# Fewer column-layout chunks and a retimed output schedule in a matmul plus batch-norm kernel

A Trainium2 kernel in Tile, reviewed for correctness before it was run.

## The reference

~~~python
import numpy as np
def setup_inputs():
    batch, m, k, n = 16, 512, 1024, 768
    return {
        "x": np.random.randn(batch, m, k).astype(np.float32),
        "weight": np.random.randn(k, n).astype(np.float32),
        "gamma": np.ones(n, dtype=np.float32),
        "beta": np.zeros(n, dtype=np.float32),
        "eps": np.float32(1e-5),
    }
def reference(x: np.ndarray, weight: np.ndarray, gamma: np.ndarray,
              beta: np.ndarray, eps: float) -> np.ndarray:
    y = np.matmul(x, weight)
    mean = np.mean(y, axis=(0, 1), keepdims=True)
    var = np.var(y, axis=(0, 1), keepdims=True)
    y_norm = (y - mean) / np.sqrt(var + eps)
    return (gamma * y_norm + beta).astype(np.float32)
import numpy as _np_drawn
_drawn = setup_inputs
def setup_inputs():
    _np_drawn.random.seed(243028848)
    return _drawn()
~~~

## The kernel before

This version passed the check below.

~~~python
from contextlib import ExitStack
import concourse.bass as bass
import concourse.tile as tile
from concourse import bass_utils, mybir
from concourse.masks import make_identity
from concourse._compat import with_exitstack
@with_exitstack
def kernel_body(
    ctx: ExitStack,
    tc: tile.TileContext,
    x: bass.AP,
    weight: bass.AP,
    gamma: bass.AP,
    beta: bass.AP,
    eps: float,
    out: bass.AP,
):
    nc = tc.nc
    f32 = mybir.dt.float32
    bf16 = mybir.dt.bfloat16
    AF = mybir.ActivationFunctionType
    ALU = mybir.AluOpType
    B, M0, K = x.shape
    Kw, N = weight.shape
    assert K == Kw
    M = B * M0
    P = 128
    NT = N // P
    KQ = K // 4
    CH = 512
    RT = CH // P
    C = M // CH
    QR = 256
    QPC = CH // QR
    JW = KQ // 64
    WAKE = 30
    FILL = 8
    EARLY = 5
    SHORT = 2
    GA = 3
    COLS = (0, 5, 10, 15)
    NA = GA * P
    PAD = 29
    WIDE = 7
    HELD = 1
    GY = 3
    x_flat = x.flatten_outer_dims()
    out_flat = out.flatten_outer_dims()
    singles = ctx.enter_context(tc.tile_pool(name="singles", bufs=1))
    xtpool = ctx.enter_context(tc.tile_pool(name="xtpool", bufs=C - EARLY))
    ypool = ctx.enter_context(tc.tile_pool(name="ypool", bufs=C + (NT - GA) * 2 + 1))
    sqpool = ctx.enter_context(tc.tile_pool(name="sqpool", bufs=4))
    psum = ctx.enter_context(tc.tile_pool(name="psum", bufs=8, space=bass.MemoryType.PSUM))
    last = {}
    def seq(bi):
        ins = bi.ins
        prev = last.get(ins.engine)
        if prev is not None:
            tc.add_manual_dep(
                ins, prev,
                mybir.DependencyInfo(mybir.DependencyClass.NoSync, mybir.DependencyReason.DATA),
                reason="order",
            )
        last[ins.engine] = ins.name
        return bi
    RING = 3 * CH // 32 * KQ // 2
    gamma_sb = singles.tile([P, NT], f32)
    beta_sb = singles.tile([P, NT], f32)
    scale = singles.tile([P, NT], f32)
    shift = singles.tile([P, NT], f32)
    ident = singles.tile([P, P], bf16)
    ring = singles.tile([P, RING], f32)
    w_sb = singles.tile([P, JW, 2, N], bf16)
    eps_sb = singles.tile([P, 1], f32)
    seq(nc.vector.memset(eps_sb, float(eps)))
    idle_sb = sqpool.tile([P, CH], bf16, tag="sq")
    seq(nc.vector.memset(idle_sb, 0.0))
    ones = singles.tile([P, P], f32)
    seq(nc.vector.memset(ones, 1.0 / M))
    full = singles.tile([P, P], f32)
    seq(nc.vector.memset(full, 1.0))
    sum1 = singles.tile([P, NA], f32)
    sum2 = singles.tile([P, NA], f32)
    sum3 = singles.tile([P, NA], f32)
    for acc in (sum1, sum2, sum3):
        seq(nc.vector.memset(acc, 0.0))
    stats = singles.tile([P, GA * len(COLS) + (NT - GA) * C + PAD, 6], f32)
    ngamma = singles.tile([P, NT], f32)
    nscale = singles.tile([P, 1], f32)
    fin = singles.tile([P, 21], f32)
    msq = singles.tile([P, GA], f32)
    mv = singles.tile([P, NT, 2], f32)
    std = singles.tile([P, NT], f32)
    tmp = singles.tile([P, NT], f32)
    rstd = singles.tile([P, 1], f32)
    warm = singles.tile([P, 1], f32)
    seq(nc.scalar.activation(warm, eps_sb, AF.Sqrt))
    xs, xT, py, ygrp, yrow, ops, ost, aff = {}, {}, {}, {}, {}, {}, {}, {}
    turns = []
    head = [0]
    def piece(words):
        if head[0] + words > RING:
            head[0] = 0
        head[0] += words
        return ring[:, head[0] - words:head[0]]
    def load_affine():
        seq(nc.vector.memset(gamma_sb, 0.0))
        seq(nc.vector.memset(beta_sb, 0.0))
        for nt in range(NT):
            seq(nc.sync.dma_start(gamma_sb[:, nt:nt + 1], gamma[nt * P:(nt + 1) * P, None]))
            seq(nc.sync.dma_start(beta_sb[:, nt:nt + 1], beta[nt * P:(nt + 1) * P, None]))
    def load_w(jw, jw1):
        rows = weight.rearrange("(i jw c e) n -> i c jw (e n)", i=4, jw=JW, e=2)
        dst = w_sb.rearrange("p jw e n -> p jw (e n)")
        for i in range(4):
            seq(nc.gpsimd.dma_start(dst[32 * i:32 * i + 32, jw:jw1], rows[i, :, jw:jw1]))
    def wake(count):
        idle_ps = psum.tile([P, CH], f32, tag="b")
        for _ in range(count):
            seq(nc.tensor.matmul(idle_ps, idle_sb[:, 0:P], idle_sb, start=True, stop=True))
    def load_x(m0, rows):
        x_bf = piece(rows // 32 * KQ // 2).bitcast(bf16).rearrange("p (t k) -> p t k", k=KQ)
        xs[m0] = x_bf
        src = x_flat[m0:m0 + rows].rearrange("(t r) k -> r t k", r=32)
        for i in range(4):
            seq(nc.gpsimd.dma_start(x_bf[32 * i:32 * i + 32], src[:, :, KQ * i:KQ * (i + 1)]))
    def turn_x(m0, t0, jw0=0, jw1=JW):
        c, half = divmod((m0 + 32 * t0) // QR, QPC)
        if c not in xT:
            xT_sb = xtpool.tile([P, JW, CH, 2], bf16, tag="xT")
            xT[c] = xT_sb
        src = xs[m0][:, t0:t0 + QR // 32].rearrange("p t k -> p (t k)").bitcast(f32)
        src = src.rearrange("p (t jw c) -> p t jw c", jw=JW, c=32)
        dst = xT[c].rearrange("p jw m e -> p (jw m e)").bitcast(f32)
        dst = dst.rearrange("p (jw q t r) -> p q t jw r", jw=JW, q=QPC, r=32)
        seq(nc.vector.transpose(dst[:, half, :, jw0:jw1], src[:, :, jw0:jw1]))
    def bank(key):
        if key not in py:
            y_ps = psum.tile([P, CH], f32, tag="b")
            py[key] = y_ps
        return py[key]
    def mm_rows(c, s, jws=range(JW)):
        y_ps = bank(("row", c, s))[:, 0:NA]
        for jw in jws:
            for e in range(2):
                seq(nc.tensor.matmul(
                    y_ps, xT[c][:, jw, s * P:(s + 1) * P, e], w_sb[:, jw, e, 0:NA],
                    start=(jw == 0 and e == 0), stop=(jw == JW - 1 and e == 1),
                    skip_group_check=True,
                ))
    def mm(nt, c, jws=range(JW), q0=0, q1=QPC):
        y_ps = bank((nt, c))[:, q0 * QR:q1 * QR]
        for jw in jws:
            for e in range(2):
                seq(nc.tensor.matmul(
                    y_ps, w_sb[:, jw, e, nt * P:(nt + 1) * P], xT[c][:, jw, q0 * QR:q1 * QR, e],
                    start=(jw == 0 and e == 0 and q0 == 0), stop=(jw == JW - 1 and e == 1),
                    skip_group_check=True,
                ))
                if turns:
                    turn_one()
    def square(c, s):
        sq_sb = sqpool.tile([P, NA], f32, tag="sq")
        py["sq", c, s] = sq_sb
        seq(nc.scalar.activation(sq_sb, py["row", c, s][:, 0:NA], AF.Square))
    def add_squares(c, s):
        eng, acc = (nc.vector, sum3) if s == RT - 1 and c < C - 3 else (nc.gpsimd, sum2)
        seq(eng.tensor_add(acc, acc, py.pop(("sq", c, s))))
    def add_rows(c, s):
        seq(nc.vector.tensor_add(sum1, py["row", c, s][:, 0:NA], sum1))
    def keep_rows(c, s):
        if c not in yrow:
            y_sb = ypool.tile([P, RT, NA], bf16, tag="y")
            yrow[c] = y_sb
        seq(nc.scalar.copy(yrow[c][:, s], py.pop(("row", c, s))[:, 0:NA]))
    def merge_rows():
        seq(nc.gpsimd.tensor_add(sum2, sum2, sum3))
    def sums_rows():
        tot_ps = psum.tile([P, CH], f32, tag="b")
        aff["tot"] = tot_ps
        for i, acc in enumerate((sum1, sum2)):
            for a in range(GA):
                seq(nc.tensor.matmul(
                    tot_ps[:, i * GA + a:i * GA + a + 1], acc[:, a * P:(a + 1) * P], ones[:, 0:1],
                    start=True, stop=True, skip_group_check=True,
                ))
    def affine_rows():
        g = slice(0, GA)
        mean, var = mv[:, g, 0], mv[:, g, 1]
        share = len(COLS) / C
        for nt in range(GA):
            seq(nc.vector.bn_aggr(mv[:, nt, :], stats_of(nt)))
        seq(nc.vector.tensor_mul(msq, mean, mean))
        seq(nc.vector.tensor_add(var, var, msq))
        seq(nc.vector.scalar_tensor_tensor(
            mean, mean, share, aff["tot"][:, 0:GA], op0=ALU.mult, op1=ALU.add))
        seq(nc.vector.tensor_mul(msq, mean, mean))
        seq(nc.vector.scalar_tensor_tensor(
            var, var, share, aff["tot"][:, GA:2 * GA], op0=ALU.mult, op1=ALU.add))
        seq(nc.vector.tensor_sub(var, var, msq))
        seq(nc.vector.tensor_scalar(var, var, 0.0, None, op0=ALU.max))
        seq(nc.scalar.activation(std[:, g], var, AF.Sqrt, bias=eps_sb, scale=1.0))
        seq(nc.vector.tensor_mul(tmp[:, g], mean, gamma_sb[:, g]))
        seq(nc.vector.reciprocal(std[:, g], std[:, g]))
        seq(nc.vector.tensor_mul(scale[:, g], std[:, g], gamma_sb[:, g]))
        diag = piece(2 * NA).rearrange("p (i a n) -> p i a n", i=2, n=P)
        aff["diag"] = diag
        for a in range(GA):
            seq(nc.vector.tensor_scalar(diag[:, 0, a], ident, scale[:, a:a + 1], None, op0=ALU.mult))
        seq(nc.vector.tensor_mul(tmp[:, g], tmp[:, g], std[:, g]))
        seq(nc.vector.tensor_sub(shift[:, g], beta_sb[:, g], tmp[:, g]))
    def shift_diag():
        for a in range(GA):
            seq(nc.vector.tensor_scalar(
                aff["diag"][:, 1, a], ident, shift[:, a:a + 1], None, op0=ALU.mult))
    def spread_rows(i):
        a_ps = psum.tile([P, CH], f32, tag="b")
        aff[i] = a_ps[:, 0:NA]
        if i == 0:
            aff["shift"] = a_ps[:, NA:NA + 1]
        seq(nc.tensor.matmul(aff[i], full, aff["diag"][:, i], start=True, stop=True))
        if i == 1:
            seq(nc.scalar.copy(sum1, aff[i]))
    def norm_rows(c, s):
        if c >= WIDE and s:
            o_sb = ypool.tile([P, 2, NA], f32, tag="y")
        else:
            o_sb = piece(2 * NA).rearrange("p (s n) -> p s n", n=NA)
        ost["row", c, s] = o_sb
        seq(nc.vector.tensor_mul(
            o_sb, yrow[c][:, s:s + 2], aff[0][:, None, :].to_broadcast([P, 2, NA]),
        ))
    def shift_rows(c, s):
        o_sb = ost["row", c, s]
        seq(nc.gpsimd.tensor_add(o_sb, o_sb, sum1[:, None, :].to_broadcast([P, 2, NA])))
    def store_rows(c, s):
        m0 = c * CH + s * P
        seq(nc.sync.dma_start(
            out_flat[m0:m0 + 2 * P, 0:NA].rearrange("(s p) n -> p s n", p=P),
            ost.pop(("row", c, s)),
        ))
    def y(nt, c):
        key, i = ((nt, c // GY), c % GY) if nt >= GA else ((0, c), nt)
        if key not in ygrp:
            y_sb = ypool.tile([P, GY, CH], bf16, tag="y")
            ygrp[key] = y_sb
        return ygrp[key][:, i]
    def stats_of(nt):
        if nt < GA:
            return stats[:, nt * len(COLS):(nt + 1) * len(COLS)]
        return stats[:, GA * len(COLS) + (nt - GA) * C:GA * len(COLS) + (nt - GA + 1) * C]
    def bn(nt, c):
        if (nt, c) == (NT - 1, C - 2):
            seq(nc.vector.bn_stats(fin[:, 3:9], py[nt, c]))
            return
        i = c if nt >= GA else COLS.index(c)
        seq(nc.vector.bn_stats(stats_of(nt)[:, i, :], py[nt, c]))
    def sum_up():
        seq(nc.vector.memset(fin[:, 0:1], float((C - 2) * CH)))
        seq(nc.vector.bn_aggr(fin[:, 1:3], stats_of(NT - 1)[:, 0:C - 2]))
        seq(nc.vector.tensor_scalar(
            fin[:, 2:3], fin[:, 2:3], float((C - 2) * CH), None, op0=ALU.mult))
    def mm_half(q):
        y_ps = psum.tile([P, CH], f32, tag="b")
        py["half", q] = y_ps[:, 0:QR]
        for jw in range(JW):
            for e in range(2):
                seq(nc.tensor.matmul(
                    y_ps[:, 0:QR], w_sb[:, jw, e, (NT - 1) * P:NT * P],
                    xT[C - 1][:, jw, q * QR:(q + 1) * QR, e],
                    start=(jw == 0 and e == 0), stop=(jw == JW - 1 and e == 1),
                ))
    def bn_half(q):
        seq(nc.vector.bn_stats(fin[:, 9 + 6 * q:15 + 6 * q], py["half", q]))
    def keep_half(q):
        seq(nc.scalar.copy(y(NT - 1, C - 1)[:, q * QR:(q + 1) * QR], py.pop(("half", q))))
    def keep(nt, c):
        seq(nc.scalar.copy(y(nt, c), py.pop((nt, c))))
    def negate_gamma():
        seq(nc.vector.tensor_scalar(ngamma, gamma_sb, -1.0, None, op0=ALU.mult))
    def finish_var(nt):
        one = slice(nt, nt + 1)
        seq(nc.vector.bn_aggr(mv[:, nt, :], stats_of(nt)))
        seq(nc.scalar.activation(std[:, one], mv[:, nt, 1:2], AF.Sqrt, bias=eps_sb, scale=1.0))
        seq(nc.vector.reciprocal(rstd, std[:, one]))
    def finish_affine(nt):
        one = slice(nt, nt + 1)
        seq(nc.scalar.activation(nscale, rstd, AF.Identity, scale=ngamma[:, one]))
        seq(nc.scalar.activation(scale[:, one], rstd, AF.Identity, scale=gamma_sb[:, one]))
        seq(nc.scalar.activation(
            shift[:, one], mv[:, nt, 0:1], AF.Identity, bias=beta_sb[:, one], scale=nscale))
    def finish(nt):
        one = slice(nt, nt + 1)
        src = stats_of(nt) if nt < NT - 1 else fin
        seq(nc.vector.bn_aggr(mv[:, nt, :], src))
        seq(nc.scalar.activation(std[:, one], mv[:, nt, 1:2], AF.Sqrt, bias=eps_sb, scale=1.0))
        seq(nc.vector.scalar_tensor_tensor(
            tmp[:, one], mv[:, nt, 0:1], -1.0, gamma_sb[:, one], op0=ALU.mult, op1=ALU.mult,
        ))
        seq(nc.vector.reciprocal(rstd, std[:, one]))
        seq(nc.vector.tensor_mul(scale[:, one], rstd, gamma_sb[:, one]))
        seq(nc.vector.scalar_tensor_tensor(
            shift[:, one], tmp[:, one], rstd, beta_sb[:, one], op0=ALU.mult, op1=ALU.add,
        ))
    def norm(nt, c, eng):
        if eng == "act":
            seq(nc.scalar.activation(
                y(nt, c), y(nt, c), AF.Identity,
                bias=shift[:, nt:nt + 1], scale=scale[:, nt:nt + 1],
            ))
        elif eng == "dve1":
            seq(nc.vector.scalar_tensor_tensor(
                y(nt, c), y(nt, c), scale[:, nt:nt + 1],
                aff["shift"].to_broadcast([P, CH]), op0=ALU.mult, op1=ALU.add,
            ))
        else:
            seq((nc.vector if eng == "dve" else nc.gpsimd).tensor_scalar(
                y(nt, c), y(nt, c), scale[:, nt:nt + 1], shift[:, nt:nt + 1],
                op0=ALU.mult, op1=ALU.add,
            ))
    def shift_to_psum(nt):
        seq(nc.vector.tensor_copy(aff["shift"], shift[:, nt:nt + 1]))
    def norm_half(nt, c, q):
        part = y(nt, c)[:, q * QR:(q + 1) * QR]
        seq(nc.vector.tensor_scalar(
            part, part, scale[:, nt:nt + 1], shift[:, nt:nt + 1], op0=ALU.mult, op1=ALU.add))
    def turn_y(nts, m0, tiles):
        o_ps = psum.tile([P, tiles, len(nts), P], bf16, tag="b")
        ops[nts, m0] = o_ps
        for s in range(tiles):
            c, i = divmod(m0 // P + s, RT)
            for a, nt in enumerate(nts):
                turns.append(((nts, m0), o_ps[:, s, a], y(nt, c)[:, i * P:(i + 1) * P]))
    def turn_one():
        _, dst, src = turns.pop(0)
        seq(nc.tensor.transpose(dst, src, ident))
    def out_copy(nts, m0, eng, late=False):
        while any(k == (nts, m0) for k, _, _ in turns):
            turn_one()
        src = ops.pop((nts, m0)).rearrange("p s a n -> p s (a n)")
        tiles, cols = src.shape[1:]
        if late:
            o_sb = xtpool.tile([P, tiles, cols], f32, tag="xT")
        else:
            o_sb = piece(tiles * cols).rearrange("p (s n) -> p s n", n=cols)
        ost[nts, m0] = o_sb
        if eng == "act":
            seq(nc.scalar.copy(o_sb, src))
        else:
            seq(nc.vector.tensor_copy(o_sb, src))
    def store(nts, m0, tiles):
        seq(nc.sync.dma_start(
            out_flat[m0:m0 + tiles * P, nts[0] * P:(nts[-1] + 1) * P].rearrange(
                "(s p) n -> p s n", p=P),
            ost.pop((nts, m0)),
        ))
    events = []
    def at(t, fn, *args):
        events.append((t, len(events), fn, args))
    Q_US, MM_US, ROW_US = 2.7, 1.75, 1.31
    t = 1.0
    arrive = {}
    order = [("x", 0), ("w", 0, 1), ("x", 1), ("w", 1, 2), ("w", 2, 4)]
    order += [("x", q) for q in range(2, SHORT * QPC)] + [("c", c) for c in range(SHORT, C)]
    for kind, n, *n1 in order:
        if kind == "w":
            at(t, load_w, n, *n1)
            t += 2.1 * (n1[0] - n)
            arrive["w", n] = t + 3.5
            if n1[0] == JW:
                at(t, make_identity, nc, ident)
            continue
        rows = QR if kind == "x" else CH
        m0 = n * rows
        if m0 == M // 2:
            at(t, load_affine)
        at(t if n < SHORT + 2 else t - 2.0, load_x, m0, rows)
        t += Q_US * rows / QR
        for i in range(rows // QR):
            tx = t + 3.2 + 1.3 * i
            if m0 < CH:
                at(tx, turn_x, m0, 0, 0, JW // 2)
                at(tx + 0.1, turn_x, m0, 0, JW // 2, JW)
            else:
                at(tx, turn_x, m0, i * QR // 32)
            for s in range(QR // P):
                arrive[(m0 + i * QR) // P + s] = tx + 1.3
    at(1.0, wake, WAKE)
    pe = 0.0
    def rows_unit(c, s, jws=range(JW), span=ROW_US):
        nonlocal pe
        pe = max(pe, arrive[c * RT + s])
        at(pe, mm_rows, c, s, jws)
        pe += span
        if jws[-1] == JW - 1:
            at(pe + 0.2, square, c, s)
            at(pe + 0.7, add_rows, c, s)
            at(pe + 0.9, add_squares, c, s)
            at(pe + 1.6, keep_rows, c, s)
    def unit(nt, c, span, jws=range(JW)):
        nonlocal pe
        pe = max(pe, arrive[c * RT + RT - 1])
        at(pe, mm, nt, c, jws)
        pe += span
        if jws[-1] == JW - 1:
            at(pe + 0.2, bn, nt, c)
            at(pe + 1.0, keep, nt, c)
    def part(w, q0, q1, jws):
        nonlocal pe
        pe = max(pe, arrive["w", w], arrive[q1 * QR // P - 1])
        for nt in range(NT):
            at(pe, mm, nt, 0, jws, q0, q1)
            pe += MM_US * len(jws) / JW * (q1 - q0) / QPC
    part(0, 0, 1, [0])
    at(pe, wake, FILL)
    part(0, 1, 2, [0])
    part(1, 0, 2, [1])
    pe = max(pe, arrive["w", 2])
    for nt in range(NT):
        unit(nt, 0, MM_US / 2, [2, 3])
    for c in range(1, C):
        if c in COLS:
            for nt in range(GA):
                unit(nt, c, MM_US)
                if c == C - 1 and nt == 1:
                    at(pe, sums_rows)
        else:
            for s in range(RT):
                rows_unit(c, s)
        if c < EARLY:
            for nt in range(GA, NT):
                unit(nt, c, MM_US)
        if c == C - 3:
            at(pe + 2.0, merge_rows)
    S = pe
    at(S - 30.0, negate_gamma)
    at(S + 0.9, affine_rows)
    at(S + 2.4, shift_diag)
    at(S + 4.4, spread_rows, 0)
    at(S + 5.6, spread_rows, 1)
    for nt in range(GA):
        at(S + 5.0, norm, nt, 0, "dve")
    ga = tuple(range(GA))
    tr, tk = S + 4.7, S + 6.3
    for c in range(C):
        if c in COLS:
            for nt in range(GA):
                if c:
                    at(tk - 3.4 + 0.8 * nt, norm, nt, c, "act")
            for s in range(0, RT, 2):
                at(tk + 0.7 * s, turn_y, ga, c * CH + s * P, 2)
                at(tk + 0.7 * s + 1.9, out_copy, ga, c * CH + s * P, "act")
                at(tk + 0.7 * s + 2.7, store, ga, c * CH + s * P, 2)
            tk += 9.6 if c else 7.2
        else:
            for s in range(0, RT, 2):
                at(tr, norm_rows, c, s)
                at(tr + 1.1, shift_rows, c, s)
                at(tr + 3.0, store_rows, c, s)
                tr += 1.85
    def outputs(nt, t0, step):
        if nt == GA:
            at(t0 - 2.3, shift_to_psum, nt)
        for b in range(C // 2):
            tb = t0 + step * b
            if nt == NT - 2 and b >= C // 2 - HELD:
                held.append(b)
                continue
            for i in range(2):
                at(tb - 2.2 + 0.5 * i, norm, nt, 2 * b + i, "dve" if tb > tr + 2.0 else "dve1" if i and nt == GA else "act")
            at(tb, turn_y, (nt,), 2 * b * CH, 2 * RT)
            at(tb + 2.2, out_copy, (nt,), 2 * b * CH, "act")
            at(tb + 2.3, store, (nt,), 2 * b * CH, 2 * RT)
    def held_outputs(nt, t0):
        for i, b in enumerate(held):
            for j in range(2):
                at(t0 - 3.0 + 0.4 * (2 * i + j), norm, nt, 2 * b + j, "dve")
            at(t0 + 0.05, turn_y, (nt,), 2 * b * CH, 2 * RT)
            at(t0 + 0.7 + 0.1 * i, out_copy, (nt,), 2 * b * CH, "act")
            at(t0 + 0.75 + 0.1 * i, store, (nt,), 2 * b * CH, 2 * RT)
    def last_outputs(nt, t0):
        for c in range(C):
            tb = t0 + 0.6 * c
            if c == 0:
                for q in range(QPC):
                    at(tb - 1.2, norm_half, nt, c, q)
                    at(tb, turn_y, (nt,), q * QR, RT // QPC)
                    at(tb + 0.4 + 0.1 * q, out_copy, (nt,), q * QR, "act", True)
                    at(tb + 0.4 + 0.1 * q, store, (nt,), q * QR, RT // QPC)
                continue
            at(tb - 1.2, norm, nt, c, "dve")
            at(tb, turn_y, (nt,), c * CH, RT)
            at(tb + 0.5, out_copy, (nt,), c * CH, "act", True)
            at(tb + 0.6, store, (nt,), c * CH, RT)
    held = []
    halves = [range(JW // 2), range(JW // 2, JW)]
    for nt in range(GA, NT):
        for c in range(EARLY, C):
            if (nt, c) == (NT - 1, C - 1):
                for q in range(QPC):
                    at(pe, mm_half, q)
                    pe += 0.9
                    at(pe + 0.2, bn_half, q)
                    at(pe + (0.4 if q == 0 else 1.0), keep_half, q)
                at(pe - 2.4, sum_up)
                continue
            for jws in halves:
                unit(nt, c, MM_US / 2 + (0.12 if nt == GA else 0.17), jws)
        if nt < NT - 1:
            at(pe + 0.55, finish_var, nt)
            at(pe + 1.6, finish_affine, nt)
        else:
            at(pe + 0.55, finish, nt)
        if nt == GA:
            outputs(nt, S + 37.0, 2.3)
        elif nt < NT - 1:
            outputs(nt, pe + 4.6, 1.85)
        else:
            held_outputs(nt - 1, pe)
            last_outputs(nt, pe + 3.0)
    events.sort(key=lambda e: e[:2])
    for _, _, fn, args in events:
        fn(*args)
_INS = ['x', 'weight', 'gamma', 'beta', 'eps']
_OUTS = [((16, 512, 768), 'float32')]
_NUMBERS = {'eps': 9.999999747378752e-06}
def kernel(**inputs):
    import numpy as _np
    import concourse.bacc as _bacc
    import concourse.tile as _tile
    from concourse import mybir as _mybir
    from concourse.bass_utils import run_bass_kernel_spmd as _run
    nc = _bacc.Bacc("TRN2", target_bir_lowering=False, num_devices=1)
    arrays, args = {}, []
    for name in _INS:
        if name in _NUMBERS:
            args.append(_NUMBERS[name])
            continue
        a = _np.ascontiguousarray(inputs[name])
        if a.dtype.kind in "iu":
            a = a.astype(_np.int64)
        arrays[f"in_{name}_dram"] = a
        args.append(nc.dram_tensor(f"in_{name}_dram", a.shape, _mybir.dt.from_np(a.dtype), kind="ExternalInput").ap())
    for i, (shape, dtype) in enumerate(_OUTS):
        dt = _mybir.dt.from_np(_np.dtype(dtype))
        args.append(nc.dram_tensor(f"out_{i}_dram", shape, dt, kind="ExternalOutput").ap())
    with _tile.TileContext(nc) as tc:
        kernel_body(tc, *args)
    r = _run(nc, [arrays], core_ids=[0])
    got = tuple(r.results[0][f"out_{i}_dram"] for i in range(len(_OUTS)))
    return got[0]
~~~

## The change

The change moves chunks 5 and 10 of the first three column tiles from the transposed layout to the row layout, so only chunks 0 and 15 still need transposing back and rescaling per column. `PAD` grows so that the statistics tile keeps its size. With less transposing to do, the outputs of column tile 3 start much earlier and at a wider step, tile 4's outputs are re-spaced, and the normalisations run a little further ahead of their transposes. Only every second pair now gives one of its normalisations to VectorE with the shift held in PSUM.

~~~diff
--- before.py
+++ after.py
@@ -37,11 +37,11 @@
     FILL = 8
     EARLY = 5
     SHORT = 2
     GA = 3
-    COLS = (0, 5, 10, 15)
+    COLS = (0, 15)
     NA = GA * P
-    PAD = 29
+    PAD = 35
     WIDE = 7
     HELD = 1
     GY = 3
     x_flat = x.flatten_outer_dims()
@@ -459,16 +459,17 @@
                 at(tr + 3.0, store_rows, c, s)
                 tr += 1.85
     def outputs(nt, t0, step):
         if nt == GA:
-            at(t0 - 2.3, shift_to_psum, nt)
+            at(t0 - 2.9, shift_to_psum, nt)
         for b in range(C // 2):
             tb = t0 + step * b
             if nt == NT - 2 and b >= C // 2 - HELD:
                 held.append(b)
                 continue
             for i in range(2):
-                at(tb - 2.2 + 0.5 * i, norm, nt, 2 * b + i, "dve" if tb > tr + 2.0 else "dve1" if i and nt == GA else "act")
+                at(tb - (2.8 if tb < tr else 2.2) + 0.5 * i, norm, nt, 2 * b + i,
+                   "dve" if tb > tr + 2.0 else "dve1" if i and nt == GA and b % 2 == 0 else "act")
             at(tb, turn_y, (nt,), 2 * b * CH, 2 * RT)
             at(tb + 2.2, out_copy, (nt,), 2 * b * CH, "act")
             at(tb + 2.3, store, (nt,), 2 * b * CH, 2 * RT)
     def held_outputs(nt, t0):
@@ -511,11 +512,11 @@
             at(pe + 1.6, finish_affine, nt)
         else:
             at(pe + 0.55, finish, nt)
         if nt == GA:
-            outputs(nt, S + 37.0, 2.3)
+            outputs(nt, S + 26.0, 3.6)
         elif nt < NT - 1:
-            outputs(nt, pe + 4.6, 1.85)
+            outputs(nt, pe + 9.0, 2.3)
         else:
             held_outputs(nt - 1, pe)
             last_outputs(nt, pe + 3.0)
     events.sort(key=lambda e: e[:2])
~~~

## The check

The check is the build for the chip, then a run in the instruction-level simulator with its race detector on. The run must end, and the outputs must be finite and agree with the reference within bounds. The ways it can end:

A. it passes
B. a data race: two accesses to the same memory (SBUF, PSUM or DRAM) that nothing orders, a PSUM bank conflict among them
C. a semaphore race: a wait that different increments can meet, or an increment or clear that is not ordered with a wait and can change what the wait sees
D. deadlock or hang: instructions wait on each other for ever, whether the build finds the cycle, the simulator stops, or the run times out
E. NaN or inf turns up in an output or on the way
F. wrong values: finite, but they differ from the reference by more than the check allows
G. a read of memory that was never written or still holds another tile's data, or an access out of bounds
H. the build refuses the kernel: no space, an operand or instruction that the hardware rules do not allow, or a check of the builder such as low-precision accumulation
I. the chip stops the program with an error

## The review, before the run

Emission order decides the data flow here. `events.sort(key=lambda e: e[:2])` orders the calls, Tile derives its dependencies from that order, and `seq` pins each engine to it. A consumer given an earlier time than its producer therefore reads what was there before; nothing makes it wait.

**Scale and shift of column tile 3 (least trust).**
- `S = pe`. Tile 3 then runs chunks 5 to 15, which is 11 chunks of two halves at 0.875 + 0.12. That is 11 × 1.99 = 21.89, so `pe` = S+21.89.
- `at(pe + 0.55, finish_var, nt)` falls at S+22.44 and `at(pe + 1.6, finish_affine, nt)` at S+23.49. Only `finish_affine` writes `scale[:, 3:4]` and `shift[:, 3:4]`.
- `outputs(nt, S + 26.0, 3.6)` puts `at(t0 - 2.9, shift_to_psum, nt)` at S+23.10.
- `tr` has advanced 28 steps of 1.85, to S+56.5. The test `tb < tr` holds and the lead is 2.8, so `norm(3, 0, "act")` falls at S+23.20.
- Both come before S+23.49. Before the change they stood at S+34.7 and S+34.8. The old leads of 2.3 and 2.2 would still have fitted, at S+23.7 and S+23.8.

Nothing else fills that column. `affine_rows` writes only `shift[:, g]` and `scale[:, g]` with `g = slice(0, GA)`, and neither tile is memset. The tiles have their slots from those partial writes, but column 3 has never been written, and the simulator holds NaN there.

`tensor_copy(aff["shift"], shift[:, nt:nt + 1])` copies NaN to PSUM. The ScalarE normalisation of chunk 0 takes NaN as scale and bias and overwrites y in place. `norm(3, 1, "dve1")` at S+23.7 has a valid scale but adds the NaN in `aff["shift"]`; chunks 5, 9 and 13 do the same. The copy is never repeated, so the NaN reaches the output. Later writes to `shift` are ordered after these reads, so this is no race.

**Tile 4 and tile 5 order.** Tile 4's affine is at S+46.48 and its first norm at S+51.08. Tile 5's `finish` is at S+68.13 and its first `norm_half` at S+69.38. Both are safe.

**ypool, 23 slots.** Phase one leaves 14 row tiles, 2 column groups and 6 early groups, 22 in all. `keep(3,6)` at S+4.98 takes the last slot. `norm_rows(1,2)` at S+6.55 frees one before `keep(3,9)` at S+10.95 needs it. After that, at most about 21 are live. The eight wide row outputs, now including chunk 10, each free a row tile as they go. No slot cycle was found.

**PSUM, 8 banks.** One long-lived spread tile, two matmul units, at most two GA transpose tiles and one or two later transpose tiles stay within eight. GA transposes end near S+17, before tile 3's begin.

**Ring.** It has 6144 words against output pieces of 768 and 1024. A row output is stored 3.0 after it is written, too soon for the ring to wrap. Tile orders the reuse.

**Statistics.** `6 + 48 + 35` equals the old `12 + 48 + 29`, so SBUF use is unchanged. `COLS.index(c)` and `share = len(COLS) / C` follow the new tuple. Chunks 5 and 10 go through `add_rows` and `add_squares`. `merge_rows` still follows the last `sum3` addition, from chunk 12.

**Operands.** `dve1` has one PSUM tensor input. No new instruction form appears, and semaphores are left to Tile.

The remaining doubt is the label: the cause is a read of bytes never written, and the visible failure is NaN from the fill.

A 3, B 1, C 1, D 5, E 52, F 3, G 33, H 2, I 0.

Forecast: E.

## The result

The version read memory that it had not written, or went out of bounds.

~~~text
RuntimeError: Attempt to read data for sbuf tensor shift_73 (id: 9) accessed memory that's uninitialized
~~~

## The repair

A later version passed the same check. Against the failing version:

~~~diff
--- before.py
+++ after.py
@@ -513,7 +513,7 @@
         else:
             at(pe + 0.55, finish, nt)
         if nt == GA:
-            outputs(nt, S + 26.0, 3.6)
+            outputs(nt, S + 27.5, 3.5)
         elif nt < NT - 1:
             outputs(nt, pe + 9.0, 2.3)
         else:
~~~

## Why

The fault is an order of emission. `events.sort(key=lambda e: e[:2])` sorts every call by its estimated time, and the calls then run in that order. Tile builds dependencies from the order in which instructions are written. A reader placed before its writer gets no wait for that writer; instead the later write is made to wait for the earlier read.

For column tile 3 (`nt == GA`) the writers are in `finish_affine`. No other call fills column 3 of `scale` or `shift`: `affine_rows` writes only `slice(0, GA)`, columns 0 to 2, and neither tile is memset.

The times follow from the code:

- Tile 3 starts at `S = pe` and runs chunks 5 to 15, which is 11 chunks of two halves. Each half takes `MM_US / 2 + 0.12` = 0.995, so `pe` ends at S + 21.89.
- `at(pe + 1.6, finish_affine, nt)` therefore falls at S + 23.49.
- `outputs(nt, S + 26.0, 3.6)` puts `at(t0 - 2.9, shift_to_psum, nt)` at S + 23.10.
- `tr` ends at S + 4.7 + 28 × 1.85 = S + 56.5, so `tb < tr` holds and the lead is 2.8. The first `norm(3, 0, "act")` falls at S + 23.20.

Both readers come 0.3 to 0.4 before the writer. `shift_to_psum` reads `shift[:, 3:4]`, and the ScalarE `norm` reads both `shift` and `scale` there. The simulator stopped at a read of `shift_73` that found uninitialised memory. The message does not say which of the two readers it was.

Two edits combine to make the fault. The start moved from S + 37.0 to S + 26.0, and the leads grew from 2.3 and 2.2 to 2.9 and 2.8. With the old leads at S + 26.0, the readers would stand at S + 23.7 and S + 23.8, after the writer (not run).

The repair changes one line to `outputs(nt, S + 27.5, 3.5)`. The start of S + 27.5 removes the fault. `shift_to_psum` moves to S + 24.6 and the first `norm` to S + 24.7, both after S + 23.49. Tile now sees write before read and orders them. This cures the fault, because the readers get the real scale and shift.

The step from 3.6 to 3.5 has nothing to do with the fault. It affects only later pairs, whose first `norm` in the failing version is at S + 26.0 + 3.6 − 2.8 = S + 26.8, already after the writer. It does not change the engine choice either: the last `tb` is S + 51.2 with the old step and S + 52.0 with the new start and step, both below S + 56.5.

The new `COLS`, the new `PAD`, the longer leads and the `b % 2 == 0` test all remain in the passing version, so none of them is wrong by itself. The order still rests on time estimates, with a margin of 1.11. Moving the start earlier by more than that could bring the fault back.

## On a chip

By the code it would do harm: ScalarE would normalise chunk 0 of column tile 3 with whatever bytes column 3 of `scale` and `shift` held, and chunks 1, 5, 9 and 13 would add the bad `aff["shift"]`, giving wrong outputs in those rows unless the bytes happened to be the right ones. What those bytes would be on a chip, and whether anything there would report it, is not shown.

## The review in hindsight

The review found the cause and worked it out: `shift_to_psum` at S+23.10 and the first `norm` at S+23.20, both ahead of `finish_affine` at S+23.49. It also checked that nothing else writes column 3. The deciding step was to compare each reader's time with its writer's through the sort.

It chose the wrong letter: E at 52 against G at 33. The first half of its closing sentence, that the cause is a read of bytes never written, was right. The step that went wrong is the second half, "the visible failure is NaN from the fill." This assumed, without support, that the simulator would let the read through and object only to the NaN downstream. Nothing in the kernel settles that. But the check lists a read of memory that was never written as an ending of its own, and the review's own chain puts that read before any NaN result. That order pointed to G.

## What to carry to other kernels

When a kernel orders its instructions by estimated times, work out the time of every writer and its first reader again after any change to a start, a step or a lead. Tile orders accesses as they are emitted, so a reader moved ahead of its writer gets no wait for it, and can build cleanly and then read old or unwritten bytes. A tile partly filled by another path has a slot but may still have unwritten columns, so check the exact columns read. When a VectorE or ScalarE read of never-written SBUF bytes is the cause, expect this simulator to stop at the read itself, ahead of the NaN it may carry.
